# A change to a kernel

A Trainium2 kernel in raw Bass. Each change is traced through the code before it is run; then its result is given, and at the end why.

## The inputs

From the reference program:

~~~python
D_MODEL = 2048
BATCH = 1
SEQ = 256
DEPTH = 1
HEAD_DIM = 128
MOBA_HEADS = 8
MOBA_BLOCK = 256
MOBA_TOPK = 3
DSA_HEADS = 8
IDX_HEADS = 16
IDX_DIM = 64
DSA_TOPK_MAX = 256
D_FF = 4 * D_MODEL
ROPE_THETA = 10000.0
Q_CHUNK = 32
RMS_EPS = 1e-6
MOBA_W = MOBA_HEADS * HEAD_DIM
DSA_W = DSA_HEADS * HEAD_DIM
IN_SIZES = (3 * MOBA_W, 3 * DSA_W, IDX_HEADS * IDX_DIM, IDX_DIM, IDX_HEADS, D_MODEL, D_MODEL)
D_IN = 3 * MOBA_W + 3 * DSA_W + IDX_HEADS * IDX_DIM + IDX_DIM + IDX_HEADS + 2 * D_MODEL
MIX_WIDTH = D_MODEL
DSWA_HEADS = (MIX_WIDTH // 2) // HEAD_DIM
DSWA_CONFIGS = ((128, 1), (512, 4), (2048, 16))
ROT_DIM = HEAD_DIM // 4
ROPE_THETA_2 = 500000.0
MLA_HEADS = (MIX_WIDTH // 2) // HEAD_DIM
Q_LORA_RANK = 512
KV_LORA_RANK = 512
QK_NOPE_DIM = 128
QK_ROPE_DIM = 64
V_HEAD_DIM = 128
D_FF_2 = 4 * D_MODEL
Q_BLOCK = 128
NORM_EPS = 1e-6
NEG_INF = -1e30
A_WIDTH = DSWA_HEADS * HEAD_DIM
IN_COLS = 3 * A_WIDTH + Q_LORA_RANK + KV_LORA_RANK + QK_ROPE_DIM
def setup_inputs(seed=0):
    out = dict(first_inputs(seed))
    for name, value in second_inputs(seed + 1).items():
        if name != "x":
            out[name + "_2"] = value
    return out
def setup_inputs(seed=0):
    import zlib
    import numpy as np
    out = dict(_drawn_inputs(seed))
    spreads = {}
    factors = {'g_pre_mix': 2.67,
     'g_post_mix': 4.01,
     'g_pre_ffn': 6.216,
     'g_post_ffn': 5.18,
     'q_latent_norm_2': 8.0,
     'kv_latent_norm_2': 2.726,
     'norm_attn_post_2': 4.732,
     'norm_mlp_pre_2': 4.114,
     'norm_mlp_post_2': 4.998}
    for name, (base, spread) in spreads.items():
        noise = np.random.default_rng([zlib.crc32(name.encode()), seed]).standard_normal(out[name].shape)
        drawn = base * np.exp(spread * noise) if base else spread * noise
        out[name] = __import__('jax').numpy.asarray(drawn.astype(out[name].dtype))
    for name, factor in factors.items():
        out[name] = (out[name] * factor).astype(out[name].dtype)
    return out
~~~

## The kernel

This version passes the check below. Parts that the changes do not touch are left out, as marked.

~~~python
from collections import deque
from contextlib import ExitStack
import numpy as np
import concourse.bass as bass
from concourse import mybir
ALU = mybir.AluOpType
ACT = mybir.ActivationFunctionType
F32 = mybir.dt.float32
F32R = mybir.dt.float32r
I32 = mybir.dt.int32
AX_X = mybir.AxisListType.X
D = 2048
# ... lines 13 to 17 left out
SCALE = 128.0 ** -0.5
MLA_SCALE = 192.0 ** -0.5
IDX_SCALE = (64.0 ** -0.5) * (16.0 ** -0.5)
RAW = 3
RAW_EARLY = 4
# ... lines 23 to 26 left out
V_C, V_SH1, V_SC1, V_SH2, V_SC2 = 0, 16, 32, 48, 64
V_GMIX, V_GFFN, V_NATT, V_NMLP, V_QL, V_KVL, V_N = 80, 96, 112, 128, 144, 148, 152
C_ID, C_COS, C_SIN, C_ICOS, C_ISIN, C_FREQ, C_N = 0, 128, 256, 512, 576, 704, 752
R_GT1, R_GPM, R_GT2, R_GPF, R_NAP, R_NMP = range(6)
SLABS = {
# ... lines 32 to 45 left out
}
FIRST = ("qi", "qB", "kB", "vB", "kA", "vA")
PHASES = (0, 4, 9, 16)
X_TILES = [(k, min(2, k1 - k)) for k0, k1 in zip(PHASES, PHASES[1:]) for k in range(k0, k1, 2)]
# ... lines 50 to 55 stand in the diff
            SLABS[f"{_b}u{_g}{_s}"] = (_w1, 2048 * _g + 1024 * _s, 1024, 0, 16)
            SLABS[f"{_b}d{_g}{_s}"] = (_w2, 1024 * _s, 1024, 16 * _g, 16 * _g + 16)
def tall(name):
    return name[0] in "fg" and name[1] == "u" and name[2:] != "00"
def slab_chunks(name):
    _, _, width, k0, k1 = SLABS[name]
# ... lines 62 to 66 left out
def plan():
# ... lines 68 to 79 left out
    def beside(chunks, other, counts):
        for c, n in zip(chunks, counts):
            out.append(c)
            for _ in range(n):
                out.append(other.pop(0))
    def phase(q):
# ... lines 86 to 94 stand in the diff
    mixed(["qA", "gb0", "yb0", "gb1", "yb1", "ga0", "ya0", "ga1", "ya1", "wo0", "wo1"], ada, 1, ADA_SKIP, True)
    mixed([f"f{p}{g}{s}" for g in range(4) for p in "ud" for s in range(2)],
          [("a", c, j) for c in (5 * D, 5 * D + 1024) for j in range(8)], 2, skip=2)
    mixed(["c2", "kr2", "q2", "uq0", "uq1", "ukv0", "ukv1", "k2", "v2", "ob0", "ob1", "oa0", "oa1"], [], 1)
    mixed([f"g{p}{g}{s}" for g in range(4) for p in "ud" for s in range(2)], [], 1)
    return out
def blocks_of(event):
    kind, name, i = event
# ... lines 103 to 109 left out
    w, c0, width, _, _ = SLABS[name]
# ... lines 111 to 117 left out
        free = [i for i in last if i < RAW or n < until[5 if i >= 5 else 3]]
# ... lines 119 to 126 left out
        self.sem, self.n, self.at = sem, 0, {}
    def tick(self, *keys):
        self.n += 1
        for k in keys:
            assert self.at.get(k, self.n) == self.n, k
            self.at[k] = self.n
        return self.sem, 1
# ... lines 134 to 141 left out
    def wait_ge(self, sem, value):
        return None
# ... lines 144 to 152 left out
    def wait_ge(self, sem, value):
        if self.seen.get(sem, 0) < value:
            self.seen[sem] = value
            self.eng.wait_ge(sem, value)
# ... lines 157 to 170 left out
        self.reciprocal, self.max, self.match_replace = eng.reciprocal, eng.max, eng.match_replace
# ... lines 172 to 180 left out
    kind = task[0]
# ... lines 182 to 188 left out
def work_order():
    events = plan()
    items, pieces, parts = [], [], {}
    side, held, pending, tiles = deque(), deque(), [], deque()
    at = {"pos": 0, "ring": 0, "done": None}
    slots = [None] * RING
    def add(*item):
        items.append(item)
# ... lines 197 to 213 left out
    def split_piece(n, j, room=None, only=()):
        _, name, i = events[n]
        width = 128 if tall(name) else SLABS[name][2]
        chunk = slab_chunks(name)[i]
        if room is None:
            slot, before = at["ring"] % RING, slots[at["ring"] % RING]
            slots[slot] = len(pieces)
            at["ring"] += 1
        else:
            slot, before = room, at["done"]
        parts.setdefault(n, []).append(len(pieces))
        add(*only, "split", len(pieces))
        pieces.append({"n": n, "ks": chunk[j], "width": width, "w": width * len(chunk[j]),
                       "c": sum(width * len(q) for q in chunk[:j]), "slot": slot, "before": before,
                       "last": j == len(chunk) - 1})
    def split(n, room=None):
        if n < len(events) and events[n][0] == "g" and n not in parts:
            for j in range(len(slab_chunks(events[n][1])[events[n][2]])):
                split_piece(n, j, room and room[j])
    def ada(n):
        add("ada", n)
        return [n] if events[n][2] == {"s": 15, "p": 3, "a": 7}[events[n][0]] else []
    def colsum(n):
        add("colsum", n)
        if events[n][0] == "s":
            for p, (k, _) in enumerate(X_TILES):
                if PHASES[events[n][1]] <= k < PHASES[events[n][1] + 1]:
                    later("turnx", p)
# ... lines 242 to 248 left out
    def evac(name, t, b):
        if (t, b) == (0, 0) and name in FIRST_EVAC:
            finish(*FIRST_EVAC[name])
        add("evac", name, t, b)
        if name in PRODUCTS:
            held.append((name, t, b))
            if len(held) > 1 and (t, b) != (1, 1):
                add("product", held.popleft())
    def run(name, rate=1, head=None, tail=None, room=None, begin=0):
# ... lines 258 to 409 left out
        run(name, head=head)
        finish("rest", c)
    def ffn(f, c):
        for g in range(4):
# ... lines 414 to 423 left out
            for s in range(2):
                hooks = None
                if (g, s) == (3, 1):
                    drain()
                    hooks = tail_hooks(1 if f == "f" else 3, f"{f}d31")
                run(f"{f}d{g}{s}", tail=hooks, room=[("M", 0) if f == "f" else ("HT", 0, 0), ("HT", 0, 1)])
# ... lines 430 to 465 stand in the diff
    later("rope", "qi")
    run("kiwi")
    later("ki")
    later("index")
    for name in FIRST[1:]:
        run(f"{name}@2", 2)
# ... lines 472 to 527 left out
def build(nc, stream, vecs, rows, consts, masks, x_in, pos_in, out):
    ctx = ExitStack()
    def sb(name, shape, dt=F32):
        return ctx.enter_context(nc.sbuf_tensor(name, shape, dt))
    def sem(name):
        return ctx.enter_context(nc.semaphore(f"s_{name}"))
    def signal(name):
        made.append(Signal(sem(name)))
        return made[-1]
    made = []
    raw = [sb(f"raw{i}", [128, 2048]) for i in range(RAW)]
    with ExitStack() as early:
        raw += [early.enter_context(nc.sbuf_tensor(f"raw{RAW + i}", [128, 2048], F32)) for i in range(RAW_EARLY)]
# ... lines 541 to 544 left out
    X = sb("X", [128, 2, D])
    with ExitStack() as early:
        MR = early.enter_context(nc.sbuf_tensor("MR", [128, 12 * 1024], F32R))
    M = sb("M", [128, 12 * 1024])
    VT = sb("VT", [128, V_N])
    CT = sb("CT", [128, C_N])
    CAUS = sb("CAUS", [128, 384])
    DB = sb("DB", [128, 384])
    QKT = sb("QKT", [128, 512])
# ... lines 554 to 560 stand in the diff
    AV = sb("AV", [128, 4, 16])
    SS = sb("SS", [128, 16])
    RS = sb("RS", [128, 8])
    ST = sb("ST", [128, 16])
    ROT = sb("ROT", [128, 288])
    POS = sb("POS", [128, 2], I32)
    TP = sb("TP", [128, 8])
    SUM = sb("SUM", [128, 8])
# ... lines 569 to 576 stand in the diff
    colsum, rowvec = signal("colsum"), signal("rowvec")
    hi, evac_a, high, scaled = signal("hi"), signal("evac_a"), signal("high"), signal("scaled")
    copied, expd, root, squared = signal("copied"), signal("expd"), signal("root"), signal("squared")
    silu_exp, xq, sine, tail_sq = signal("silu_exp"), signal("xq"), signal("sine"), signal("tail_sq")
    xnorm_v, affine_v = signal("xnorm_v"), signal("affine_v")
    lo, acc, summed, mods = signal("lo"), signal("acc"), signal("summed"), signal("mods")
    evac_v, halves, roped, stat = signal("evac_v"), signal("halves"), signal("roped"), signal("stat")
# ... lines 584 to 587 left out
    idn = CT[:, C_ID:C_ID + 128]
    events, items, pieces = work_order()
    last_piece = {p["n"]: i for i, p in enumerate(pieces)}
    place = raw_slots(events)
# ... lines 592 to 602 left out
    def m4(u):
        return Mu(u, 4, "p (t n) -> p t n", t=2)
# ... lines 605 to 614 left out
    PLACE = {"qi": (0, 1024), "qB": (8, 1024), "kB": (10, 1024), "vB": (6, 1024), "kA": (2, 1024), "vA": (4, 1024),
             "qA": (0, 1024), "c2": (4, 1024), "q2": (0, 1024), "k2": (2, 1024), "v2": (4, 1024),
             "uq0": (4, 1536), "uq1": (5, 1536), "ukv0": (8, 2048), "ukv1": (9, 2048)}
    def stage(name):
        base, _, q = name.partition("@")
# ... lines 620 to 626 left out
    def m_dst(name, t, b, width):
        u, row = PLACE[name.partition("@")[0]]
# ... lines 629 to 633 left out
        kind = stage(name)
        if kind == "down":
            return b == 0 and (name[:2] == "ob" or name[2] == "0")
        return kind in ("first", "gate", "up") or (kind == "m" and b == 0)
# ... lines 638 to 681 left out
    REST = ((6, 2, 0), (8, 4, 0), (8, 4, 2), (12, 4, 0), (12, 4, 2))
# ... lines 683 to 702 left out
    def turn_place(task, seg):
        kind = task[0]
        if kind == "turnx":
            k, nk = X_TILES[task[1]]
            return task, 5 + task[1] % 2, k, HT[:, k:k + nk]
        if kind == "gm":
            k = 8 * task[3] + 2 * seg
            return (*task, seg), 4 + seg, 2 * seg, U[:, k:k + 2]
        if kind == "mix":
            d = U[:, 8 + 2 * seg:10 + 2 * seg] if task[1] == 0 else HT[:, 2 * seg:2 * seg + 2]
            return (*task, seg), 4 + seg, 2 * seg, d
        if kind == "latents":
            k = 2 * (seg - 1)
            return (*task, seg), 3 + seg, k, U[:, 8 + k:10 + k]
        k0, _, j = REST[seg]
        return (*task, seg), 4 + j // 2, k0 + j, HT[:, k0 + j:k0 + j + 2]
    def turn_keys(task, seg):
        kind, k = task[0], turn_place(task, seg)[2]
# ... lines 721 to 729 left out
    def arrived(n):
        i, turn, _ = place[n]
        return landed[i], 16 * turn
    def read_last(n):
        return lo(last_piece[n]) if events[n][0] == "g" else acc((n, 1))
    def by_rows(n):
        return events[n][0] == "a" and events[n][1] // D in (2, 5)
    def acc_width(n):
        kind, q, _ = events[n]
        return {"p": 256, "a": 1024}.get(kind) or 256 * (PHASES[q + 1] - PHASES[q])
    def mods_key(n):
        kind, c, _ = events[n]
# ... lines 742 to 747 stand in the diff
    def products_of(c):
# ... lines 749 to 762 stand in the diff
        for t in range(2):
            for half in range(2):
                a = slice(1024 * half, 1024 * half + 1024)
                e.wait_ge(*xnew((3, t, 2 * half + 1)))
# ... lines 767 to 776 stand in the diff
        e.dma_start(Mu(4, 2), rows[R_GT1].partition_broadcast(128)).then_inc(row_in[R_GT1], 16)
        for t in range(2):
            for b in range(2):
# ... lines 780 to 786 left out
        e.wait_ge(*halves(("o", "M", 7)))
# ... lines 788 to 790 left out
    def tensor(e):
        free = {b: () for b in range(8)}
        def bank_mm(name, ps, t, b, first, last):
# ... lines 794 to 799 left out
            for p in ps:
                H, L = piece_memory(p)
                ks = pieces[p]["ks"]
                for j, k in enumerate(ks):
# ... lines 804 to 807 left out
                    done = (t, b) == (1, nb - 1) and k == ks[-1]
# ... lines 809 to 818 left out
        def thin(name, ps):
# ... lines 820 to 823 left out
            for p in ps:
                H, L = piece_memory(p)
# ... lines 826 to 838 left out
        def tile(name, ps, i):
# ... lines 840 to 842 left out
            for p in ps:
                H, L = piece_memory(p)
                for j, k in enumerate(pieces[p]["ks"]):
                    for t in range(2):
                        a, ready = lhs(name, k, t)
                        e.wait_ge(*halves(ready))
# ... lines 849 to 855 left out
        def row_vec(n):
            i = events[n][2]
            if i == 0:
                for s, k in free[4]:
                    e.wait_ge(*s(k))
            e.wait_ge(*silu("c"))
# ... lines 862 to 868 stand in the diff
        def column_sums(n):
            e.wait_ge(ones_set, 1)
            if events[n][0] == "p":
                for s, k in free[7]:
                    e.wait_ge(*s(k))
# ... lines 874 to 882 stand in the diff
            if not by_rows(n):
                for s, k in free[4]:
                    e.wait_ge(*s(k))
                e.wait_ge(*acc((n, 1)))
                for j in range(acc_width(n) // 128):
                    ins = e.matmul(bank[4][:, j:j + 1], ACC[:, 128 * j:128 * j + 128], ONES[:, 0:1], start=True, stop=True)
                ins.then_inc(*colsum.tick((n, 1)))
                free[4] = [(mods, mods_key(n))]
                return
            for i in range(2):
# ... lines 893 to 895 left out
                e.matmul(bank[4 + i][:, :], ONES[:, :], ACC[:, 512 * i:512 * i + 512], start=True,
                         stop=True).then_inc(*colsum.tick((n, i)))
                free[4 + i] = [(summed, (n, i))]
        def pair(task, seg, src, ready):
            key, b, k, _ = turn_place(task, seg)
            for s, q in free[b]:
                e.wait_ge(*s(q))
            for i in range(2):
                for t in range(2):
                    s, q = ready(t, k + i)
                    e.wait_ge(*s(q))
                    ins = e.transpose(bank[b][:, 256 * i + 128 * t:256 * i + 128 * t + 128], src(t, k + i), idn)
            ins.then_inc(*turned.tick(key))
            if task[0] in ("gm", "mix"):
                free[b] = [(halves, turn_keys(task, seg)[-1])]
            else:
                free[b] = [(scaled, (*task, seg))]
# ... lines 913 to 927 stand in the diff
            _, f, g, s = task
            pair(task, seg, lambda t, k: m2(2 * s)[:, t, 128 * k:128 * k + 128],
                 lambda t, k: (evac_v, (f"{f}u{g}{s}", t, k // 4)))
        def turn_mix(task, seg):
            s = task[1]
            pair(task, seg, lambda t, k: m4(8)[:, t, 1024 * s + 128 * k:1024 * s + 128 * k + 128],
# ... lines 934 to 1099 left out
    def scalar(e):
        tmp = [None]
        ztile = [None] * 4
        def split(p):
            n, before = pieces[p]["n"], pieces[p]["before"]
            H, _ = piece_memory(p)
            c, w = pieces[p]["c"], pieces[p]["w"]
            e.wait_ge(*arrived(n))
# ... lines 1108 to 1120 stand in the diff
            e.activation(QKT[:, :], src, ACT.Square, accum_out=total).then_inc(*squared.tick(key))
        def float_out(task, seg, scale, shift):
            key, b, k, d = turn_place(task, seg)
            e.wait_ge(*turned(key))
            if tmp[0] is not None:
                e.wait_ge(*tmp[0][0](tmp[0][1]))
            nk = X_TILES[task[1]][1] if task[0] == "turnx" else 2
            for i in range(nk):
# ... lines 1129 to 1131 left out
                ins = e.activation(TMP[:, 256 * i:256 * i + 256], bank[b][:, 256 * i:256 * i + 256], ACT.Identity, **kw)
                ins.then_inc(*scaled.tick((*task, seg) if i == nk - 1 else (*task, seg, "first")))
            e.wait_ge(*scaled((*task, seg)))
# ... lines 1135 to 1164 stand in the diff
            key, b, _, d = turn_place(task, seg)
            e.wait_ge(*turned(key))
            e.activation(d[:, :, 0, :], bank[b][:, :].rearrange("p (k n) -> p k n", k=2), ACT.Copy,
                         scale=1.0 if task[0] == "gm" else 0.5).then_inc(*high.tick(key))
        def turn_latents(task, seg):
# ... lines 1170 to 1177 left out
            e.wait_ge(*stat("lat"))
            e.activation(RS[:, 0:4], RS[:, 0:4], ACT.Sqrt).then_inc(*root.tick("lat"))
            e.wait_ge(*stat("rlat"))
            for t in range(2):
                for i in range(2):
                    a = m2(4)[:, t, 512 * i:512 * i + 512]
                    e.activation(a, a, ACT.Identity,
                                 scale=RS[:, 2 * t + i:2 * t + i + 1]).then_inc(*affine.tick(("lat", t, i)))
# ... lines 1186 to 1219 left out
        def update(c, t, i):
            a = slice(512 * i, 512 * i + 512)
            if c == 0:
                e.wait_ge(*xnew((c, t, i)))
                e.activation(xn(c, t)[:, a], X[:, t, a], ACT.Square,
                             accum_out=SS[:, 8 + 4 * t + i:9 + 4 * t + i]).then_inc(*tail_sq.tick((c, t, i)))
        def factor(c):
            for t in range(2):
# ... lines 1228 to 1230 left out
                e.activation(Mu(0, 2), X[:, t, :], ACT.Square,
                             accum_out=SS[:, 8 + 4 * t:9 + 4 * t]).then_inc(*tail_sq.tick((c, t, 3)))
# ... lines 1233 to 1254 left out
        def kr(task, seg):
            if seg == 0:
                e.wait_ge(*turned(("thin", "kr2")))
                e.wait_ge(*stat(("rn", 1)))
                for t in range(2):
                    e.activation(KI[:, t, 0:64], bank[7][:, 128 * t:128 * t + 64], ACT.Identity,
                                 scale=RN[:, t:t + 1]).then_inc(*copied.tick(("thin", "kr2") if t else ("kr2", 0)))
# ... lines 1262 to 1282 left out
        def attention(task, seg):
# ... lines 1284 to 1314 left out
            if 0 <= h < 8:
                for t, (a, b) in enumerate(HALF):
                    e.wait_ge(*maxed((A, h, t)))
                    e.activation(PB[:, a:b], PB[:, a:b], ACT.Exp, bias=ST[:, t:t + 1], scale=-1.0,
                                 accum_out=ST[:, 2 + t:3 + t]).then_inc(*expd.tick((A, h, t)))
# ... lines 1320 to 1336 left out
        def evac(name, t, b):
            kind = stage(name)
            bw = min(SLABS[name][2], 512)
            p = bank[2 * t + b][:, 0:bw]
            if kind == "out":
                if name == "wo1" and (t, b) == (0, 0):
                    e.wait_ge(ones_set, 1)
                    e.activation(ST[:, 8:9], ONES[:, 0:1], ACT.Sqrt)
                e.wait_ge(*gemm((name, t, b)))
                s = int(name[-1])
                square(p, (name, t, b), SS[:, 4 * t + 2 * s + b:4 * t + 2 * s + b + 1])
                return
            if kind == "add_out":
                c, s = PRODUCTS[name]
                if s == 1 and (t, b) == (0, 0):
                    e.wait_ge(ones_set, 1)
                    e.activation(ST[:, 8:9], ONES[:, 0:1], ACT.Sqrt)
                e.wait_ge(*evac_v((name, t, b)))
                square(y_dst(s, t, b), (name, t, b), SS[:, 4 * t + 2 * s + b:4 * t + 2 * s + b + 1])
                return
            if not by_act(name, t, b):
                return
            e.wait_ge(*gemm((name, t, b)))
            if kind == "gate":
                y = {"gb1": "yb0", "ga0": "yb1", "ga1": "ya0"}.get(name)
                if y:
                    e.wait_ge(*evac_v((y, t, b)))
                e.activation(m2(6)[:, t, 512 * b:512 * b + 512], p, ACT.Tanh,
                             scale=0.5).then_inc(*evac_a.tick((name, t, b)))
            elif kind == "up":
                dst = m2(2 * int(name[3]))[:, t, 512 * b:512 * b + 512]
                kw = {}
                if late_factor(name):
                    e.wait_ge(*stat(("rn", late_factor(name))))
                    kw = dict(scale=RN[:, t:t + 1])
                e.activation(dst, p, ACT.Relu, **kw).then_inc(*evac_a.tick((name, t, b)))
            elif kind == "down":
                e.activation(y_dst(int(name[-1]), t, b), p, ACT.Copy).then_inc(*evac_a.tick((name, t, b)))
            else:
                kw = {}
                if late_factor(name):
                    e.wait_ge(*stat(("rn", late_factor(name))))
                    kw = dict(scale=RN[:, t:t + 1])
                e.activation(m_dst(name, t, b, bw), p, ACT.Identity if kw else ACT.Copy,
                             **kw).then_inc(*evac_a.tick((name, t, b)))
# ... lines 1382 to 1387 left out
        def tile_out(name, i):
            key, z, d = tile_place(name, i)
# ... lines 1390 to 1393 left out
            e.activation(z, bank[i % 4][:, 256:512], ACT.Copy).then_inc(*evac_a.tick((name, i)))
            e.wait_ge(*evac_v((name, i, "u")))
            e.activation(d[:, 0, :], z, ACT.Copy).then_inc(*high.tick(key))
# ... lines 1397 to 1401 left out
        e.wait_ge(vec_in, 16)
        e.activation(TMP[:, 0:16], VT[:, V_C:V_C + 16], ACT.Exp, scale=-1.0).then_inc(*silu_exp.tick("c"))
        tmp[0] = silu, "c"
        for kind, *what in work_of(items, "ACT"):
# ... lines 1406 to 1409 left out
            elif kind == "evac":
                evac(*what)
                if stage(what[0]) == "branch" and what[0][:2] == "ya":
                    tmp[0] = mixed, (int(what[0][2]), what[1], what[2])
            elif kind == "thin":
# ... lines 1415 to 1424 stand in the diff
                row_copy(*what)
            elif kind == "turn":
                turn(*what)
            elif kind == "high":
                higher(*what)
# ... lines 1430 to 1441 left out
    def vector(e):
        tmp = [None]
        freed = [None]
        def split(p):
            n = pieces[p]["n"]
            H, L = piece_memory(p)
            c, w = pieces[p]["c"], pieces[p]["w"]
            e.wait_ge(*hi(p))
            e.tensor_tensor(L, raw[place[n][0]][:, c:c + w], H.bitcast(F32), ALU.subtract).then_inc(*lo.tick(p))
        def ada(n):
            kind, _, i = events[n]
            w = acc_width(n)
            ks = {"p": range(4 * i, 4 * i + 4), "s": (i,), "a": (2 * i, 2 * i + 1)}[kind]
            a = ACC[:, 0:w]
            for t, k in enumerate(ks):
                cs = VT[:, V_C + k:V_C + k + 1]
                r = raw[place[n][0]][:, w * t:w * t + w]
                if kind == "p":
# ... lines 1460 to 1466 stand in the diff
                    e.tensor_scalar(a, r, cs, None, ALU.mult).then_inc(*acc.tick(key))
                else:
                    e.wait_ge(acc.sem, acc.n)
                    e.scalar_tensor_tensor(a, r, cs, a, ALU.mult, ALU.add).then_inc(*acc.tick(key))
        def take_shift(slot, vcol, c, nc_, p):
            a = AV[:, slot, c:c + nc_]
            e.wait_ge(vec_in, 16)
            e.tensor_tensor(a, p, VT[:, vcol + c:vcol + c + nc_], ALU.add).then_inc(*mods.tick(("av", slot, c)))
        def take_scale(slot, vcol, gcol, c, nc_, p):
            a = AV[:, slot, c:c + nc_]
            e.wait_ge(vec_in, 16)
            e.tensor_tensor(a, p, VT[:, vcol + c:vcol + c + nc_], ALU.add).then_inc(*mods.tick(("plain", slot, c)))
            e.wait_ge(*mods(("plain", slot, c)))
            e.scalar_tensor_tensor(a, a, 1.0, VT[:, gcol + c:gcol + c + nc_], ALU.add,
                                   ALU.mult).then_inc(*mods.tick(("av", slot, c)))
        def column_sums(n):
            kind, col, _ = events[n]
            part, half = col // D, col % D // 1024
            freed[0] = n
            if by_rows(n):
                g = Mu(4, 2)
                e.wait_ge(row_in[R_GT1 if part == 2 else R_GT2], 16)
                for i in range(2):
                    dst = g[:, 1024 * half + 512 * i:1024 * half + 512 * i + 512]
                    e.wait_ge(*colsum((n, i)))
                    e.tensor_tensor(dst, bank[4 + i][:, :], dst, ALU.add).then_inc(*summed.tick((n, i)))
                return
            e.wait_ge(*colsum((n, 1)))
# ... lines 1495 to 1499 left out
            elif part == 3:
                take_shift(2, V_SH2, 8 * half, 8, bank[4][:, 0:8])
            else:
# ... lines 1503 to 1513 stand in the diff
            f = TMP[:, 0:256 * nk].rearrange("p (k n) -> p k n", k=nk)
            e.wait_ge(*high(key))
            e.tensor_tensor(d[:, :, 1, :], f, d[:, :, 0, :].bitcast(F32),
# ... lines 1517 to 1531 stand in the diff
            key, b, _, d = turn_place(task, seg)
            e.wait_ge(*high(key))
            e.scalar_tensor_tensor(d[:, :, 1, :], bank[b][:, :].rearrange("p (k n) -> p k n", k=2),
                                   1.0 if task[0] == "gm" else 0.5, d[:, :, 0, :].bitcast(F32), ALU.mult,
                                   ALU.subtract).then_inc(*halves.tick(*turn_keys(task, seg)))
        def turn_latents(task, seg):
# ... lines 1538 to 1540 left out
            e.wait_ge(*squared(("lat", 1, 1)))
            mean(RS[:, 0:4], SS[:, 0:4], 512, "lat")
            e.wait_ge(*root("lat"))
            e.reciprocal(RS[:, 0:4], RS[:, 0:4]).then_inc(*stat.tick("rlat"))
        def normed(c, t, i):
            a = slice(512 * i, 512 * i + 512)
            e.wait_ge(*stat(("rn", c, t)))
            e.tensor_scalar(xn(c, t)[:, a], X[:, t, a], RS[:, t:t + 1], None, ALU.mult).then_inc(*xnorm_v.tick(("n", c, t, i)))
# ... lines 1549 to 1552 left out
        def rope_part(name, z, heads, half, cos, sin, seg):
# ... lines 1554 to 1559 left out
            for i in range(2):
                x2 = v[:, :, (1 - i) * half:(2 - i) * half]
                sv = sin(t)[:, i * half:(i + 1) * half].unsqueeze(1).to_broadcast([128, step, half])
                e.tensor_tensor(f[:, :, i * half:(i + 1) * half], x2, sv, ALU.mult).then_inc(*roped.tick((name, seg, i)))
# ... lines 1564 to 1566 left out
            e.tensor_tensor(x1, x1, cv, ALU.mult).then_inc(*roped.tick((name, seg, 2)))
# ... lines 1568 to 1574 left out
        def icos(t):
            return CT[:, C_ICOS + 32 * t:C_ICOS + 32 * t + 32]
        def isin(t):
            return CT[:, C_ISIN + 64 * t:C_ISIN + 64 * t + 64]
        def heads(u, nh=8):
# ... lines 1580 to 1586 stand in the diff
                e.wait_ge(*s(k))
            if name in ("uq", "q2", "k2"):
                e.wait_ge(*angle("rot"))
            if name == "qi":
# ... lines 1591 to 1599 left out
        def ki(task, seg):
            if seg == 0:
                return
            e.wait_ge(*copied(("thin", "kiwi")))
# ... lines 1604 to 1607 left out
        def kr(task, seg):
            e.wait_ge(*copied(("thin", "kr2")))
            e.wait_ge(*angle("rot"))
            rope_part("kr", lambda t: KI[:, t, 0:64].unsqueeze(1), 1, 32, lambda t: ROT[:, 48 * t + 16:48 * t + 48],
                      lambda t: ROT[:, 96 + 96 * t + 32:96 + 96 * t + 96], seg)
        def rotary(task, seg):
# ... lines 1614 to 1620 stand in the diff
                    e.tensor_scalar(A[:, 48 * t:48 * t + 48], CT[:, C_FREQ:C_FREQ + 48], PF[:, t:t + 1], None,
                                    ALU.mult).then_inc(*angle.tick(("a", t)))
                e.wait_ge(*angle(("a", 1)))
            turn_by = 0.0 if seg < 2 else 0.25
            if seg in (0, 2):
                if seg == 2:
                    e.wait_ge(*sine(1))
                e.tensor_scalar(K, A, 1.0 / (2.0 * np.pi), turn_by, ALU.mult, ALU.add).then_inc(*angle.tick((seg, 0)))
# ... lines 1629 to 1633 left out
                for i, part in enumerate(TWO_PI_PARTS):
                    e.wait_ge(*angle((seg, 2 + i)))
                    e.scalar_tensor_tensor(R2, K, -part, src, ALU.mult, ALU.add).then_inc(*angle.tick((seg, 3 + i)))
# ... lines 1637 to 1676 left out
                e.tensor_scalar(S, S, SENT, -NEG, ALU.is_equal, ALU.mult).then_inc(*picked.tick("is"))
# ... lines 1678 to 1681 left out
        def attention(task, seg):
            A = task[1]
            step = seg - 2 if A == "M" else seg - 1
            scale = MLA_SCALE if A == "M" else SCALE
# ... lines 1686 to 1802 left out
            e.tensor_reduce(RS[:, 2 + t:3 + t], SS[:, 4 * t:4 * t + 4], AX_X, ALU.add).then_inc(*stat.tick(("sum", c, t)))
# ... lines 1804 to 1920 left out
    parts = []
# ... lines 1922 to 1925 left out
    consts, masks = shape_constants()
# ... lines 1927 to 1936 left out
~~~

## The check

Each version is built for the chip and then run in the instruction-level simulator with its race detector on. The run must end, and the outputs must be finite and agree with the reference within bounds. A version can fail by a data race, a semaphore race, a deadlock, NaN or inf, wrong values, a read of memory that it has not written, or a refusal by the build. The simulator fills memory that was never written with NaN and refuses most reads of bytes that still belong to an earlier tile.

## Change 1, to the kernel above

~~~diff
--- before.py
+++ after.py
@@ -50,6 +50,7 @@
 for _n in FIRST:
     for _q in range(3):
         SLABS[f"{_n}@{_q}"] = (*SLABS[_n][:3], PHASES[_q], PHASES[_q + 1])
+SLABS["qi@0"], SLABS["qi@1"] = (*SLABS["qi"][:3], 0, 2), (*SLABS["qi"][:3], 2, PHASES[2])
 for _b, _w1, _w2 in (("f", "w_ff1", "w_ff2"), ("g", "w_up_2", "w_down_2")):
     for _g in range(4):
         for _s in range(2):
@@ -86,9 +87,9 @@
         return [("g", f"{n}@{q}", i) for n in FIRST for i in range(len(slab_chunks(f"{n}@{q}")))]
     columns = [("s", q, k) for q in (1, 2) for k in range(16)]
     chunks = phase(0)
-    out += [("p", 0, i) for i in range(4)] + [("p", 1, 0), ("p", 1, 1), chunks.pop(0), ("p", 1, 2), ("p", 1, 3)]
-    beside(chunks, columns, (1, 2, 2, 1, 2, 2, 2, 2, 2, 1, 1))
-    beside(phase(1), columns, (1, 1, 1, 1, 1, 1, 1, 1, 1, 1, 1, 1, 1, 1, 0, 0, 0, 0))
+    out += [("p", 0, i) for i in range(4)] + [chunks.pop(0), ("p", 1, 0), ("p", 1, 1), chunks.pop(0), ("p", 1, 2), ("p", 1, 3)]
+    beside(chunks, columns, (1, 2, 2, 2, 2, 2, 2, 2, 1))
+    beside(phase(1), columns, [1] * 16 + [0] * 3)
     assert not columns
     mixed(["qi@2", "kiwi", "qB@2", "kB@2", "vB@2", "kA@2", "vA@2"], [], 1)
     ada = [("a", c, j) for c in (3 * D, 3 * D + 1024, 2 * D, 2 * D + 1024, 4 * D, 4 * D + 1024) for j in range(8)]
@@ -430,36 +431,61 @@
             if g == 1 and f == "f":
                 add("row", f, 1)
                 later("srow", f)
-    def first_sums(*ns):
-        for n in ns:
-            ada(n)
-            add("rowvec", n)
-            if n == 0:
-                add("xnorm")
-                add("xturn", 0)
-                add("xturn", 1)
-    first_sums(0, 1, 2, 3)
+    def sums(n, dve=True):
+        if dve:
+            add("ada", n)
+        add("rowvec", n)
+    add("xsquare", 0)
+    add("xnorm", 0)
+    for n in range(3):
+        sums(n)
+    for p in range(2):
+        add("xq", p, 0)
+    add("xsquare", 1)
+    sums(3)
+    add("xsquare", 2)
     add("rowcopy", 3)
+    add("xnorm", 1)
+    add("xq", 0, 1)
     colsum(3)
-    first_sums(4)
+    add("xturn", 0)
+    split_piece(4, 0, only=("ACT",))
     add("xhalves", 0)
-    split(6)
-    first_sums(5, 7, 8)
-    for t in range(2):
-        for b in range(2):
-            if (t, b) == (1, 1):
-                add("rowcopy", 8)
-                colsum(8)
-            add("bank", "qi@0", parts[6], t, b, True, False)
-    at["done"] = parts[6][-1]
+    add("DVE", "split", parts[4][0])
+    split_piece(4, 1)
+    add("xq", 1, 1)
+    add("bank", "qi@0", parts[4], 0, 0, True, True)
+    evac("qi@0", 0, 0)
+    sums(5, False)
+    add("bank", "qi@0", parts[4], 0, 1, True, True)
+    add("xturn", 1)
+    evac("qi@0", 0, 1)
+    sums(6)
+    split(7)
+    for b in range(2):
+        add("bank", "qi@0", parts[4], 1, b, True, True)
+        evac("qi@0", 1, b)
+    at["done"] = parts[4][-1]
+    add("bank", "qB@0", parts[7], 0, 0, True, False)
+    for n in (8, 9):
+        sums(n)
+    add("rowcopy", 9)
+    add("bank", "qB@0", parts[7], 0, 1, True, False)
+    split_piece(10, 0)
+    colsum(9)
     add("xhalves", 1)
-    at["pos"] = 9
+    split_piece(10, 1)
+    for b in range(2):
+        add("bank", "qB@0", parts[7], 1, b, True, False)
+    at["done"] = parts[7][-1]
+    at["pos"] = 10
     later("rot")
     for q in range(2):
         for name in FIRST:
             if (name, q) == ("vA", 0):
                 finish("rot")
-            run(f"{name}@{q}", begin=1 if (name, q) == ("qi", 0) else 0)
+            if (name, q) != ("qi", 0):
+                run(f"{name}@{q}", begin=1 if (name, q) == ("qB", 0) else 0)
         flush()
         finish("turnx", X_TILES.index((PHASES[q + 1], 2)))
     run("qi@2")
@@ -554,7 +580,7 @@
     RT = sb("RT", [128, 512])
     TMP = sb("TMP", [128, 512])
     ACC = sb("ACC", [128, 1792])
-    PB, PTB, FIRST_ROW = ACC[:, 1024:1408], ACC[:, 1408:1792], ACC[0:1, 512:768]
+    PB, PTB, FIRST_ROW = ACC[:, 1024:1408], ACC[:, 1408:1792], ACC[0:1, 512:1024]
     ONES = sb("ONES", [128, 128])
     KI = sb("KI", [128, 2, 128])
     WI = sb("WI", [128, 2, 16])
@@ -569,8 +595,8 @@
     RN = sb("RN", [128, 2])
     bank = [ctx.enter_context(nc.psum_tensor(f"ps{i}", [128, 512], F32)) for i in range(8)]
     landed = [sem(f"raw{i}_landed") for i in range(RAW + RAW_EARLY)]
-    vec_in, const_in, caus_in = sem("vec_in"), sem("const_in"), sem("caus_in")
-    x_landed = [sem(f"x{t}_in") for t in range(2)]
+    vec_in, const_in, table_in, caus_in = sem("vec_in"), sem("const_in"), sem("table_in"), sem("caus_in")
+    x_landed = [sem(f"x{i}_in") for i in range(3)]
     pos_landed, ln_in, stored, ones_set = sem("pos_in"), sem("ln_in"), sem("stored"), sem("ones_set")
     row_in = [sem(f"row{i}_in") for i in range(6)]
     gemm, turned, score, value = signal("gemm"), signal("turned"), signal("score"), signal("value")
@@ -742,6 +768,8 @@
         if kind == "p":
             return "av", 1, 2 * c
         return ("av", 1, PHASES[c]) if kind == "s" else ("av", c // D - 1, c % D // 128)
+    def both_by_pe(n):
+        return events[n] == ("p", 1, 0)
     def x_part(p, t):
         k, nk = X_TILES[p]
         return (QKT, RT)[t][:, 256 * (p % 2):256 * (p % 2) + 128 * nk]
@@ -749,14 +777,17 @@
         return [n for n in PRODUCTS if PRODUCTS[n][0] == c] if c else ["wo0", "wo1"]
     def sync(e):
         e.dma_start(VT[:, :], vecs).then_inc(vec_in, 16)
-        for t in range(2):
-            e.dma_start(X[:, t, :], x_in[0, 128 * t:128 * t + 128, :]).then_inc(x_landed[t], 16)
+        e.dma_start(X[:, 0, :], x_in[0, 0:128, :]).then_inc(x_landed[0], 16)
         for n, (off, w) in enumerate(offs):
+            if n in (3, 4):
+                a = slice(1024 * (n - 3), 1024 * (n - 3) + 1024)
+                e.dma_start(X[:, 1, a], x_in[0, 128:256, a]).then_inc(x_landed[n - 2], 16)
             i, _, m = place[n]
             if m >= 0:
                 if events[m][0] == "p":
                     e.wait_ge(*rowvec(m))
-                e.wait_ge(*read_last(m))
+                if not both_by_pe(m):
+                    e.wait_ge(*read_last(m))
             src = stream[off:off + 128 * w].rearrange("(p n) -> p n", p=128)
             e.dma_start(raw[i][:, 0:w], src).then_inc(landed[i], 16)
         view = out.rearrange("a (t p) n -> p (a t) n", p=128)
@@ -767,10 +798,12 @@
                 e.dma_start(view[:, t, a], X[:, t, a]).then_inc(stored, 16)
         e.wait_ge(stored, 64)
     def gpsimd(e):
-        e.dma_start(CT[:, :], consts).then_inc(const_in, 16)
+        e.dma_start(CT[:, 0:C_COS], consts[:, 0:C_COS]).then_inc(const_in, 16)
         e.dma_start(POS[:, :], pos_in).then_inc(pos_landed, 16)
+        e.memset(ONES[:, :], 1.0).then_inc(ones_set, 1)
+        e.wait_ge(*rowvec(9))
+        e.dma_start(CT[:, C_COS:C_N], consts[:, C_COS:C_N]).then_inc(table_in, 16)
         e.dma_start(CAUS[:, :], masks[0]).then_inc(caus_in, 16)
-        e.memset(ONES[:, :], 1.0).then_inc(ones_set, 1)
         e.wait_ge(*halves(("o", "B", 7)))
         e.dma_start(DB[:, :], masks[1]).then_inc(ln_in, 16)
         e.wait_ge(*halves(("o", "A", 7)))
@@ -862,7 +895,8 @@
             e.wait_ge(*arrived(n))
             for t in range(4):
                 k = 4 * i + t
-                ins = e.matmul(bank[4][0:1, 0:256], VT[:, V_C + k:V_C + k + 1], raw[place[n][0]][:, 512 * t:512 * t + 256],
+                w = 512 if both_by_pe(n) else 256
+                ins = e.matmul(bank[4][0:1, 0:w], VT[:, V_C + k:V_C + k + 1], raw[place[n][0]][:, 512 * t:512 * t + w],
                                start=k == 0, stop=k == 15)
             ins.then_inc(*rowvec.tick(n))
             free[4] = [(copied, ("row", n))]
@@ -874,9 +908,14 @@
                 e.wait_ge(*copied(("row", n)))
                 for j in range(2):
                     e.matmul(bank[7][:, j:j + 1], FIRST_ROW[:, 128 * j:128 * j + 128], ONES[0:1, 0:1], start=True, stop=True)
+                part = events[n][1] == 1
                 e.wait_ge(*acc((n, 1)))
                 for j in range(2):
-                    ins = e.matmul(bank[7][:, 2 + j:3 + j], ACC[:, 128 * j:128 * j + 128], ONES[:, 0:1], start=True, stop=True)
+                    if part:
+                        e.matmul(bank[7][:, 2 + j:3 + j], FIRST_ROW[:, 256 + 128 * j:384 + 128 * j], ONES[0:1, 0:1],
+                                 start=True, stop=False)
+                    ins = e.matmul(bank[7][:, 2 + j:3 + j], ACC[:, 128 * j:128 * j + 128], ONES[:, 0:1], start=not part,
+                                   stop=True)
                 ins.then_inc(*colsum.tick((n, 1)))
                 free[7] = [(mods, mods_key(n))]
                 return
@@ -913,15 +952,19 @@
         def x_turn(p):
             (k, nk), b = X_TILES[p], 5 + p % 2
             e.wait_ge(const_in, 16)
-            for s, q in free[b]:
-                e.wait_ge(*s(q))
+            for q0 in ((5, 6) if p < 2 else (b,)):
+                for s, q in free[q0]:
+                    e.wait_ge(*s(q))
             for i in range(nk):
                 for t in range(2):
                     e.wait_ge(*xq((p, t)))
-                    ins = e.transpose(bank[b][:, 256 * i + 128 * t:256 * i + 128 * t + 128],
-                                      x_part(p, t)[:, 128 * i:128 * i + 128], idn)
+                    o = bank[5 + i][:, 128 * t:128 * t + 128] if p < 2 else bank[b][:, 256 * i + 128 * t:256 * i + 128 * t + 128]
+                    ins = e.transpose(o, x_part(p, t)[:, 128 * i:128 * i + 128], idn)
             ins.then_inc(*turned.tick(("turnx", p)))
-            free[b] = [(halves, ("h", 0, k + nk - 1, 1))] if p < 2 else [(scaled, ("turnx", p, 0))]
+            if p < 2:
+                free[5] = free[6] = [(halves, ("h", 0, k + nk - 1, 1))]
+            else:
+                free[b] = [(scaled, ("turnx", p, 0))]
         def turn_x(task, seg):
             x_turn(task[1])
         def turn_u(task, seg):
@@ -1108,13 +1151,14 @@
             if before is not None:
                 e.wait_ge(*gemm(("piece", before)))
             e.activation(H, raw[place[n][0]][:, c:c + w], ACT.Copy).then_inc(*hi.tick(p))
-        def x_norm():
-            for t in range(2):
-                e.wait_ge(x_landed[t], 16)
-                e.activation(m4(8)[:, t, :], X[:, t, :], ACT.Square,
-                             accum_out=SS[:, t:t + 1]).then_inc(*squared.tick(("x", t)))
-            e.wait_ge(*stat("x"))
-            e.activation(RS[:, 0:2], RS[:, 0:2], ACT.Sqrt).then_inc(*root.tick("x"))
+        def x_square(i):
+            a = slice(0, 2048) if i == 0 else slice(1024 * i - 1024, 1024 * i)
+            e.wait_ge(x_landed[i], 16)
+            e.activation(m4(8)[:, min(i, 1), a], X[:, min(i, 1), a], ACT.Square,
+                         accum_out=SS[:, i:i + 1]).then_inc(*squared.tick(("x", i)))
+        def x_norm(t):
+            e.wait_ge(*stat(("x", t)))
+            e.activation(RS[:, t:t + 1], RS[:, t:t + 1], ACT.Sqrt).then_inc(*root.tick(("x", t)))
         def square(src, key, total):
             if squared.n:
                 e.wait_ge(squared.sem, squared.n)
@@ -1135,30 +1179,32 @@
             f = TMP[:, 0:256 * nk].rearrange("p (k n) -> p k n", k=nk)
             e.activation(d[:, :, 0, :], f, ACT.Copy).then_inc(*high.tick(key))
             tmp[0] = halves, turn_keys(task, seg)[-1]
-        def x_turn(p):
+        def x_quarter(p, t):
             k, nk = X_TILES[p]
-            e.wait_ge(*stat("rx"))
-            if p > 1:
-                e.wait_ge(*turned(("turnx", p - 2)))
-            for t in range(2):
-                e.activation(x_part(p, t), X[:, t, 128 * k:128 * k + 128 * nk], ACT.Identity,
-                             scale=RS[:, t:t + 1]).then_inc(*xq.tick((p, t)))
+            e.wait_ge(*stat(("rx", t)))
+            e.activation(x_part(p, t), X[:, t, 128 * k:128 * k + 128 * nk], ACT.Identity,
+                         scale=RS[:, t:t + 1]).then_inc(*xq.tick((p, t)))
         def row_copy(n):
+            w = 512 if events[n][1] else 256
             if n > 3:
                 e.wait_ge(*colsum((3, 1)))
             e.wait_ge(*rowvec(n))
-            e.activation(FIRST_ROW, bank[4][0:1, 0:256], ACT.Copy).then_inc(*copied.tick(("row", n)))
+            e.activation(FIRST_ROW[:, 0:w], bank[4][0:1, 0:w], ACT.Copy).then_inc(*copied.tick(("row", n)))
         def x_halves(p):
             key, b, k, d = turn_place(("turnx", p), 0)
             e.wait_ge(*mods(("av", 1, k)))
             e.wait_ge(*turned(key))
             for i in range(2):
-                e.activation(d[:, i, 0, :], bank[b][:, 256 * i:256 * i + 256], ACT.Identity, scale=AV[:, 1, k + i:k + i + 1],
+                if i:
+                    e.wait_ge(*affine_v((p, 1)))
+                e.activation(d[:, i, 0, :], bank[5 + i][:, 0:256], ACT.Identity, scale=AV[:, 1, k + i:k + i + 1],
                              bias=AV[:, 0, k + i:k + i + 1]).then_inc(*high.tick((key, i)))
             tmp[0] = halves, turn_keys(key, 0)[-1]
         def turn_x(task, seg):
-            x_turn(task[1])
             k = X_TILES[task[1]][0]
+            e.wait_ge(*turned(("turnx", task[1] - 2)))
+            for t in range(2):
+                x_quarter(task[1], t)
             e.wait_ge(*mods(("av", 1, max(q for q in PHASES if q <= k))))
             float_out(task, seg, lambda k: AV[:, 1, k:k + 1], lambda k: AV[:, 0, k:k + 1])
         def turn_const(task, seg):
@@ -1415,10 +1461,12 @@
                 thin(*what)
             elif kind == "tileout":
                 tile_out(*what)
+            elif kind == "xsquare":
+                x_square(*what)
             elif kind == "xnorm":
-                x_norm()
-            elif kind == "xturn":
-                x_turn(*what)
+                x_norm(*what)
+            elif kind == "xq":
+                x_quarter(*what)
             elif kind == "xhalves":
                 x_halves(*what)
             elif kind == "rowcopy":
@@ -1460,7 +1508,7 @@
                     r = raw[place[n][0]][:, 512 * t + 256:512 * t + 512]
                 e.wait_ge(*arrived(n))
                 key = (n, 1) if k == ks[-1] else (n, 0, k)
-                if k == 0:
+                if k == 0 or (kind == "p" and both_by_pe(n - 1) and t == 0):
                     e.wait_ge(*silu("c"))
                     if freed[0] is not None:
                         e.wait_ge(*colsum((freed[0], 1)))
@@ -1503,11 +1551,14 @@
                 take_scale(3, V_SC2, V_GFFN, 8 * half, 8, bank[4][:, 0:8])
         def mean(r, ss, width, key):
             e.tensor_scalar(r, ss, 1.0 / width, EPS, ALU.mult, ALU.add).then_inc(*stat.tick(key))
-        def x_norm():
-            e.wait_ge(*squared(("x", 1)))
-            mean(RS[:, 0:2], SS[:, 0:2], D, "x")
-            e.wait_ge(*root("x"))
-            e.reciprocal(RS[:, 0:2], RS[:, 0:2]).then_inc(*stat.tick("rx"))
+        def x_norm(t):
+            e.wait_ge(*squared(("x", 2 * t)))
+            if t:
+                e.tensor_tensor(SS[:, 1:2], SS[:, 1:2], SS[:, 2:3], ALU.add).then_inc(*stat.tick("x sum"))
+                e.wait_ge(*stat("x sum"))
+            mean(RS[:, t:t + 1], SS[:, t:t + 1], D, ("x", t))
+            e.wait_ge(*root(("x", t)))
+            e.reciprocal(RS[:, t:t + 1], RS[:, t:t + 1]).then_inc(*stat.tick(("rx", t)))
         def low_out(task, seg):
             key, _, _, d = turn_place(task, seg)
             nk = X_TILES[task[1]][1] if task[0] == "turnx" else 2
@@ -1517,15 +1568,18 @@
                             ALU.subtract).then_inc(*halves.tick(*turn_keys(task, seg)))
             tmp[0] = halves, turn_keys(task, seg)[-1]
         def x_halves(p):
-            key, b, k, d = turn_place(("turnx", p), 0)
-            e.wait_ge(*high((key, 1)))
+            key, _, k, d = turn_place(("turnx", p), 0)
+            e.wait_ge(*turned(key))
             e.wait_ge(*tmp[0][0](tmp[0][1]))
+            for i in (1, 0):
+                if i == 0:
+                    e.wait_ge(*high((key, 0)))
+                e.tensor_scalar(TMP[:, 256 * i:256 * i + 256], bank[5 + i][:, 0:256], AV[:, 1, k + i:k + i + 1],
+                                AV[:, 0, k + i:k + i + 1], ALU.mult, ALU.add).then_inc(*affine_v.tick((p, i)))
             for i in range(2):
-                f = TMP[:, 256 * i:256 * i + 256]
-                e.tensor_scalar(f, bank[b][:, 256 * i:256 * i + 256], AV[:, 1, k + i:k + i + 1], AV[:, 0, k + i:k + i + 1],
-                                ALU.mult, ALU.add).then_inc(*affine_v.tick((p, i)))
-                e.wait_ge(*affine_v((p, i)))
-                e.tensor_tensor(d[:, i, 1, :], f, d[:, i, 0, :].bitcast(F32),
+                e.wait_ge(*affine_v((p, 0)))
+                e.wait_ge(*high((key, i)))
+                e.tensor_tensor(d[:, i, 1, :], TMP[:, 256 * i:256 * i + 256], d[:, i, 0, :].bitcast(F32),
                                 ALU.subtract).then_inc(*halves.tick(*turn_keys(key, 0)[2 * i:2 * i + 2]))
             tmp[0] = halves, turn_keys(key, 0)[-1]
         def turn_const(task, seg):
@@ -1580,7 +1634,7 @@
             return lambda t: m2(u)[:, t, :].rearrange("p (h d) -> p h d", h=nh)
         def rope(task, seg):
             name = task[1]
-            e.wait_ge(const_in, 16)
+            e.wait_ge(table_in, 16)
             for s, k in {"uq": [*in_m("uq0"), *in_m("uq1")], "q2": in_m("q2") if name == "q2" else (),
                          "k2": in_m("k2") if name == "k2" else ()}.get(
                              name, in_m(name if name == "qA" else f"{name}@2") if name in PLACE and name not in ("uq", "q2", "k2") else ()):
@@ -1614,7 +1668,7 @@
             PF, A, K, R2, SI = ST[:, 6:8], M[:, 4096:4192], M[:, 4192:4288], M[:, 4288:4384], M[:, 4384:4480]
             if seg == 0:
                 e.wait_ge(pos_landed, 16)
-                e.wait_ge(const_in, 16)
+                e.wait_ge(table_in, 16)
                 e.tensor_copy(PF, POS[:, :]).then_inc(*angle.tick("pf"))
                 e.wait_ge(*angle("pf"))
                 for t in range(2):
~~~

### Trace

**Step 1. Hunks in order.**
- SLABS: `qi@0` covers k 0–1, `qi@1` k 2–8.
- `plan`: events reordered, new counts.
- `work_order`: explicit opening; new items `xsquare`, `xq`; `xnorm` per row tile; event 5 without `ada`.
- `FIRST_ROW` grows to ACC[0:1, 512:1024].
- Semaphores: `table_in`, three `x_landed`.
- `both_by_pe`; sync loads X tile 1 in halves before stream entries 3 and 4 and drops one slot wait.
- gpsimd: constants split in two, `ONES` memset earlier, a wait on `rowvec(9)`.
- `row_vec`: 512 columns of bank 4 for event 5; `column_sums` adds that row into bank 7.
- PE `x_turn`: for p < 2, banks 5 and 6 by i.
- ACT: `x_square`, `x_norm(t)`, `x_quarter`, wider `row_copy`, `x_halves` with a wait on `affine_v`.
- DVE: ACC start condition, `x_norm(t)`, `x_halves` rewritten; rope and rotary wait on `table_in`.

**Step 2. Do the plan counts close?** A raw slot holds 2048 columns, so a 1024-wide slab has two k per chunk. Phase 0 was 6 × 2 = 12 chunks, matching one pop plus 11 counts. Now `qi@0` gives 1 and the others 10, so 11. Two are popped, and nine counts (1, 2×7, 1) sum to 16. Phase 1 was 18 and is 19 with four `qi@1` chunks; the counts are 16 ones and 3 zeros. 16 + 16 = 32 columns, so `assert not columns` holds. Indices: 0–3 are p0, 4 is `qi@0`, 5 and 6 are ("p",1,0) and ("p",1,1), 7 is the first `qB@0` chunk, 8 and 9 end p1, 10 is the second `qB@0` chunk. The literals agree.

**Step 3. Event 5 without DVE.** `acc((5,1))` is never ticked. Who asks for it? `if not both_by_pe(m): e.wait_ge(*read_last(m))` skips it, and `rowvec(m)` still guards the slot. In event 6, t = 0 and k = 4, `both_by_pe(n - 1)` selects events[5], so ACC is overwritten after `colsum((3,1))`. The chain then runs k = 4..15. The k = 0..3 share sits in bank 4 columns 256–511.

**Step 4. Is that bank 4 share right?** The k = 0 matmul has `start` and w = 512, so it clears the bank's bits and writes every column. k = 1..3 accumulate 512 wide, and later events touch 0:256 only. `row_copy(9)` waits on `rowvec(9)` and takes 512 columns; `row_copy(3)` takes 256, since events[3][1] is 0. In bank 7, `start=True, stop=False` on column 2+j is followed at once by the ACC matmul with `start=False`, on a set bit. The next j clears the bits but leaves finished data, as the PSUM page of the Trainium skill states. Numerically sound.

**Step 5. Does the longer FIRST_ROW collide?** The p sums use ACC 0:256. The s sums use 0:1280 and overlap it, but their k = 0 waits on `colsum((freed[0], 1))` with freed = 9, after the last FIRST_ROW matmul. The ACT copy for 9 waits on `colsum((3, 1))`. Closed.

**Step 6. X and the norms.** n = 3 increments x_landed[1], n = 4 x_landed[2]. `x_square(1)` and `(2)` write separate halves of one scratch row and SS columns 1 and 2. DVE `x_norm(1)` waits on `squared(("x", 2))`, adds, waits on "x sum", and only then takes the mean. The reciprocal waits on `root`. `x_quarter` waits on `("rx", t)`. For p ≥ 2 the wait on `turned(p-2)` now stands in `turn_x`. Closed.

**Step 7. Constants.** The memset precedes the gpsimd wait on `rowvec(9)`, so `colsum(3)` can get `ones_set` and no cycle forms. PE needs only `idn`, in columns 0:C_COS under `const_in`. Rotary and rope wait on `table_in`, and `later("rot")` puts that wait early on DVE. Readers in the left-out lines cannot be checked.

**Step 8. Banks 5 and 6.** PE fills both and ticks `turned`. ACT reads bank 5 first, while DVE starts with i = 1 in bank 6. ACT takes bank 6 only after `affine_v((p, 1))`; DVE takes bank 5 only after `high((key, 0))`. Tile 1's transposes wait on the final `halves` key of tile 0. No bank is shared at one time, and the crossed waits make no cycle.

**Step 9. The scalars of the first DVE operation in `x_halves`.** The removed line is `e.wait_ge(*high((key, 1)))`. It went before every DVE read, and ACT's `high` comes after `e.wait_ge(*mods(("av", 1, k)))`. So that wait also ordered the AV values, which DVE itself writes in `take_scale`. What orders them now?

For p = 0, DVE's items run `colsum 3`, then `xhalves 0`; the split between them is `only=("ACT",)`. `take_scale` ends in `scalar_tensor_tensor(a, a, 1.0, ...)` into AV[:, 1, 0:2], ticking `mods(("av", 1, 0))`. The next printed DVE waits are `turned(key)` and `tmp`. `turned` comes from PE transposes that waited on `const_in`, empty bank lists and `xq`. `xq` waited on `("rx", t)`. None of these waits on `mods`. PE ran `colsum(3)` earlier, but that precedes DVE's AV write and does not follow it.

The first operation is i = 1: `tensor_scalar(TMP[:, 256:512], bank[6], AV[:, 1, k+1:k+2], AV[:, 0, k+1:k+2], ...)`. It reads AV[:, 1, 1:2] as a pointer scalar with no wait on its writer. The i = 0 operation is covered, because `high((key, 0))` follows ACT's `mods` wait.

**Step 10. Does DVE's queue order close this?** The VectorE page of the Trainium skill says the drain does not make a same-engine read-after-write safe; a [P,1] result used as the next operation's scalar was read stale. The passing code waits in such places: `mods(("plain", slot, c))` inside `take_scale`, and `acc.sem, acc.n` in `ada`. So the pair is unordered.

**Step 11. Could `tmp` or tile 1 close it?** For p = 1, `tmp` is the `halves` of p = 0, ticked before `colsum 9`. One DVE split stands between, waiting on `hi`, which does not follow `mods`. So that pair has no semaphore either. For p = 0 the initial DVE `tmp` and the p branch of `column_sums` are left out. The printed names suggest a TMP guard, not a wait on AV.

**Step 12. Weighing.** The counts, the split sum, the bank exchange and the constants close. The remaining fault is the lost ordering between DVE's AV write and the i = 1 `tensor_scalar` in `x_halves(0)`. It is present on every schedule, before any value comparison. A detector that tracks completion should report a data race on AV. The doubt lies in the left-out lines and in how strictly same-engine pairs are judged.

Verdict before the run: it fails with a data race (chance of passing: 30 in 100).

### Result

The version failed with a data race.

~~~text
RaceCondition: Single-core race (core 0)
READ(AV) without proper synchronization with prior op WRITE(AV) which is DVE instruction #27, but this READ is only synchronized with DVE instructions through #26.
Prior Instruction I-4794 : DVE TensorScalarPtr wait:S[s_mods]>=2 out=[dt.float32@AV_set+16:[[64, 128], [1, 2]]] in=[dt.float32@AV_set+16:[[64, 128], [1, 2]], 1, dt.float32@VT_set+80:[[152, 128], [1, 2]]] op0=AluOpType.add reverse0=False op1=AluOpType.mult reverse1=False apply_transpose=False is_tensor_scalar_addr=False is_scalar_tensor_tensor=True is_tensor_tensor_scan=False negate_second_output=False  update:S[s_mods]++1
Current Instruction I-4796 : DVE TensorScalarPtr wait:S[s_turned]>=1 out=[dt.float32@TMP_set+256:[[512, 128], [1, 256]]] in=[dt.float32@ps6_set:[[512, 128], [1, 256]], dt.float32@AV_set+17:[[64, 128], [1, 1]], dt.float32@AV_set+1:[[64, 128], [1, 1]]] op0=AluOpType.mult reverse0=False op1=AluOpType.add reverse1=False apply_transpose=False is_tensor_scalar_addr=False is_scalar_tensor_tensor=False is_tensor_tensor_scan=False negate_second_output=False  update:S[s_affine_v]++1
~~~

## Trying a fix

Steps 9 and 10 found this fault. I-4794 is the last operation of `take_scale`, writing AV+16 and AV+17; I-4796 is the i = 1 `tensor_scalar` of `x_halves(0)`, reading AV+17 with only `s_turned` >= 1. A wait on `mods(("av", 1, k))` before the loop also covers tile 1.

~~~diff
--- before.py
+++ after.py
@@ -1570,4 +1570,5 @@
         def x_halves(p):
             key, _, k, d = turn_place(("turnx", p), 0)
+            e.wait_ge(*mods(("av", 1, k)))
             e.wait_ge(*turned(key))
             e.wait_ge(*tmp[0][0](tmp[0][1]))
~~~

The wait covers the write of AV columns 16 and 17, and the shift columns too if, as the ACT side relies on, they are ticked before it. `colsum 3` and `colsum 9` precede the two `xhalves` items on DVE, so no cycle forms, and the keys 0 and 2 are the ones ACT already uses. The remaining risk is a second fault behind this early stop, in the new opening or in left-out lines such as other readers of the constants. Chance of passing: 80 in 100.

The patched version passed the check.

The pass confirms that the wait on `mods(("av", 1, k))` orders the i = 1 scalar read after its writer, and that nothing else stops this version; the patched version was not run on a chip. The patch cures the fault. DVE still does not wait for ACT's `high` before it reads bank 6, so the two engines can still work on the two banks at once. Tile 1's pair is mended by the same line, though no run tested it alone.

## Why change 1 failed

Before the change, DVE's `x_halves` began with `e.wait_ge(*high((key, 1)))`, and ACT ticks `high` only after its own wait on `mods(("av", 1, k))`. That detour through ACT ordered DVE's AV write before DVE's AV read.

The deciding rule is the VectorE page's: the DRAIN does not make a same-engine read-after-write safe. It measured stale [P,1] scalars on trn2, from `tensor_reduce`, with nothing between. A chip can thus be harmed when `turned` is already met; this pair was not run there.

The trace in hindsight. The forecast was right. Step 9 decided it and named the exact pair; step 10 gave the rule.

Two statements are false:
- Step 5, "The s sums use 0:1280": true only of q = 1. For q = 2, 256 × (16 − 9) gives 0:1792. The wait on freed = 9 belongs to the q = 1 sums; the q = 2 sums come after them, so the closure still holds.
- Step 11, "One DVE split stands between": none does. `split_piece(10, 0)` precedes `colsum(9)` and `split_piece(10, 1)` follows `add("xhalves", 1)`. The p = 1 pair is still unordered.

Step 2 rested on the left-out `slab_chunks`; step 11 left the initial `tmp` and the p branch open. The message settles that neither orders the p = 0 pair, and that same-engine pairs are judged. The patched version's pass leaves no failure from the other hunks under this check.

To carry over. When a change moves or removes a cross-engine wait so that an operation can start earlier, list every operand that the old wait ordered, including [P,1] scalars that the same engine wrote just before, and for each find a semaphore wait or an explicit drain that still orders it, directly or through another engine.
